# Transformer layer with linear, stick-breaking and cross attention and product-key experts

A Trainium2 kernel in raw Bass, and a series of changes to it. Each change is traced through the code, then its result is given.

The kernel runs one layer as a sequence of `nc.Block` stages, with tensors passed between them in on-chip buffers such as `h` and `act_t`. Sync streams 80 weight tiles into `w_raw`, a ring of `RAW` = 4 slots. `tile_hi` on the scalar engine and `tile_lo` then split each tile into a high and a low half in a ring of `SPLIT` = 8 slots, and `three` multiplies with these halves. The semaphores `tile_loaded`, `w_hi_done` and `w_split` order loads, splits and matmuls, while `psum_full` and the evacuation counters order the tensor engine against the readers of its banks. In the product-key stage vector picks the top keys with the generators `top` and `combine`, which `lockstep` interleaves, while gpsimd splits the later weight tiles.

## The inputs

The reference program's inputs, by name, type and shape:

~~~text
x: float32 [1, 512, 1024]
mem: float32 [1, 256, 1024]
mix_norm_g: float32 [1, 1024]
w_in: float32 [1, 1024, 3088]
gla_conv_w: float32 [1, 4, 1024]
gla_gate_w: float32 [1, 16, 256]
gla_gate_b: float32 [1, 256]
gla_out_norm_g: float32 [1, 128]
sb_out_norm_g: float32 [1, 512]
w_out: float32 [1, 1024, 1024]
xattn_norm_g: float32 [1, 1024]
mem_norm_g: float32 [1, 1024]
w_xq: float32 [1, 1024, 1024]
w_xkv: float32 [1, 1024, 2048]
w_xo: float32 [1, 1024, 1024]
ffn_norm_g: float32 [1, 1024]
peer_w_q: float32 [1, 1024, 2048]
peer_sub_keys: float32 [1, 8, 2, 128, 128]
peer_u: float32 [1, 16384, 1024]
peer_v: float32 [1, 16384, 1024]
final_norm_g: float32 [1024]
~~~

## The kernel

This version passes the check below. Parts that the changes do not touch are left out, as marked.

~~~python
from contextlib import ExitStack
import numpy as np
import concourse.bass as bass
from concourse import mybir
F32 = mybir.dt.float32
F32R = mybir.dt.float32r
U32 = mybir.dt.uint32
ALU = mybir.AluOpType
ACT = mybir.ActivationFunctionType
AX = mybir.AxisListType
P = 128
D = 1024
DC = D // P
T = 512
TB = T // P
M = 256
MB = M // P
EPS = 1e-6
GH, GDK, GDV, LOWRANK = 4, 64, 128, 16
GATE_NORM = 16.0
CONV = 4
CONV_BLOCKS = (2 * GH * GDK + GH * GDV) // P
SH, SD = 8, 64
XH, XD = 4, 256
PH, NKEYS, TOPK = 8, 128, 16
HP = 2 * PH
SLOTS = PH * TOPK
HALF = T // 2
NEG = -3.0e38
LEVELS = [64, 32, 16, 8, 4, 2, 1]
Q_CONV, Q_OG, Q_SBQ, Q_SBK, Q_SBV, Q_OUT, Q_XK, Q_XV, Q_XQ, Q_XO, Q_PQ = 0, 2, 3, 4, 5, 6, 8, 10, 12, 14, 16
NQUADS = 20
NTILES = 4 * NQUADS
RAW, SPLIT = 4, 8
V_MIX, V_XA, V_MEM, V_FFN, V_CONV, V_GATEB, V_GLAG, V_SBG = 0, 8, 16, 24, 32, 64, 66, 67
NVEC = 71
C_ID, C_ONES, C_TRI, C_IOTA16 = 0, 128, 256, 384
NCONST = 400
SOFF = [0, 512, 896, 1152]
SLEN = [512, 384, 256, 128]
STOT = 1280
# ... lines 42 to 62 left out
    def bank(self, name):
        return self.at[name] % self.banks
    def full(self, name):
        return self.base + self.at[name] + 1
    def read(self, name):
        n = self.at[name]
        return self.who[n], self.value[n]
    def before(self, name):
        n = self.at[name] - self.banks
        return None if n < 0 else (self.who[n], self.value[n])
def layer(nc, A, out, stop_after=None, probe=None):
    top = ExitStack()
    def sem(name):
        return top.enter_context(nc.semaphore(name))
    def sb(stack, name, shape, dt=F32):
        return stack.enter_context(nc.sbuf_tensor(name, shape, dt))
    psum_full = sem("psum_full")
# ... lines 80 to 87 left out
    C = Counts()
    loads = [0]
    steps = {"act": 0, "dve": 0, "pool": 0}
    chains = {"act": act_chain, "dve": dve_chain, "pool": pool_chain}
    def link(eng, who, ins):
        steps[who] += 1
        ins.then_inc(chains[who], 1)
        eng.wait_ge(chains[who], steps[who])
    psum = [top.enter_context(nc.psum_tensor(f"bank{b}", [P, 512], F32)) for b in range(8)]
# ... lines 97 to 107 left out
    h_scratch = nc.dram_tensor("h_scratch", [P, TB, D], F32, kind="Internal").ap()
    xf_scratch = nc.dram_tensor("xf_scratch", [P, 2, DC, HALF], F32, kind="Internal").ap()
# ... lines 110 to 112 left out
    def load_tile(sp, n):
        if n >= NTILES:
            return
        if n >= RAW:
            sp.wait_ge(w_split, n - RAW + 1)
        sp.dma_start(w_raw[:, n % RAW], A["w_tiles"][:, n]).then_inc(tile_loaded[n % RAW], 16)
    def load_tiles(sp, a, b):
        for n in range(a, b):
            load_tile(sp, n + RAW)
    def tile_hi(act, w, n, first):
        act.wait_ge(tile_loaded[n % RAW], 16 * (n // RAW + 1))
        if n - SPLIT >= first:
            act.wait_ge(psum_full, tile_last[n - SPLIT])
        nc.scalar.activation(w[0][:, n % SPLIT], w_raw[:, n % RAW], ACT.Identity).then_inc(w_hi_done, 1)
    def tile_lo(queue, w, n, engine=nc.vector):
        queue.wait_ge(w_hi_done, n + 1)
        engine.tensor_tensor(w[1][:, n % SPLIT], w_raw[:, n % RAW], w[0][:, n % SPLIT].bitcast(F32),
                                ALU.subtract).then_inc(w_split, 1)
    def pair(stack, name, shape):
        return sb(stack, name + "_hi", shape, F32R), sb(stack, name + "_lo", shape, F32R)
    def opened(pe, g, name):
        old = g.before(name)
        if old:
# ... lines 136 to 144 left out
        def _(sp):
            for t in range(TB):
                sp.dma_start(h[:, t], A["x"][:, t]).then_inc(x_block[t], 16)
            sp.dma_start(const[:], A["const"]).then_inc(small_loaded, 16)
            sp.dma_start(iota_t[:], A["iota"]).then_inc(small_loaded, 16)
            sp.dma_start(vec[:], A["vec"]).then_inc(small_loaded, 16)
            for n in range(RAW):
                load_tile(sp, n)
            sp.wait_ge(small_loaded, 48)
    loads[0] = 48
    def rsqrt_mean(dve, stack, name, var, n):
        pass
    def norm_transpose(name, src, nt, width, gain_at, dst, chunk0=0, parts=None, summed=None, loaded=None):
        nc_chunks = width // P
        stack = ExitStack()
        sq = sb(stack, name + "_sq", [P, width])
        stat = sb(stack, name + "_stat", [P, 5, nt])
        xs = sb(stack, name + "_xs", [P, nt, width])
        total = stat[:, 0, :] if summed is None else summed
        a_sum, a_sqrt, d_scaled = sem(name + "_sum"), sem(name + "_sqrt"), sem(name + "_scaled")
        a_hi, d_lo = sem(name + "_hi_done"), sem(name + "_lo_done")
        plan = [((t, c), "dve") for t in range(nt) for c in range(0, nc_chunks, 4)]
        g = Groups(C, plan)
        sums = nt if summed is None else 0
        with nc.Block() as block:
            @block.scalar
            def _(act):
                if summed is None:
                    for t in range(nt):
                        if loaded:
                            act.wait_ge(loaded[t], 16)
                        if t:
                            act.wait_ge(a_sum, t)
                        nc.scalar.activation(sq[:], src[:, t, :], ACT.Square,
                                             accum_out=stat[:, 0, t:t + 1]).then_inc(a_sum, 1)
                act.wait_ge(a_sum, sums + 1)
                nc.scalar.activation(stat[:, 2, :], stat[:, 1, :], ACT.Sqrt).then_inc(a_sqrt, 1)
                if parts:
                    for t in range(nt):
                        wait_read(act, g, (t, nc_chunks - 4))
                        cols = slice(t * P, (t + 1) * P)
                        nc.scalar.activation(parts[0][:, :, cols], dst[:, :, cols], ACT.Identity).then_inc(a_hi, 1)
            @block.vector
            def _(dve):
                if sums:
                    dve.wait_ge(a_sum, sums)
                nc.vector.tensor_scalar(stat[:, 1, :], total, 1.0 / width, EPS, ALU.mult,
                                        ALU.add).then_inc(a_sum, 1)
                dve.wait_ge(a_sqrt, 1)
                link(dve, "dve", nc.vector.reciprocal(stat[:, 2, :], stat[:, 2, :]))
                link(dve, "dve", nc.vector.tensor_tensor(stat[:, 3, :], stat[:, 2, :], stat[:, 2, :], ALU.mult))
                link(dve, "dve", nc.vector.tensor_tensor(stat[:, 3, :], stat[:, 3, :], stat[:, 1, :], ALU.mult))
                link(dve, "dve", nc.vector.tensor_scalar(stat[:, 3, :], stat[:, 3, :], -0.5, 1.5, ALU.mult, ALU.add))
                link(dve, "dve", nc.vector.tensor_tensor(stat[:, 4, :], stat[:, 3, :], stat[:, 2, :], ALU.mult))
                def scale(t):
                    nc.vector.tensor_scalar(xs[:, t, :], src[:, t, :], stat[:, 4, t:t + 1], None,
                                            ALU.mult).then_inc(d_scaled, 1)
                def low_part(t):
                    cols = slice(t * P, (t + 1) * P)
                    dve.wait_ge(a_hi, t + 1)
                    nc.vector.tensor_tensor(parts[1][:, :, cols], dst[:, :, cols], parts[0][:, :, cols].bitcast(F32),
                                            ALU.subtract).then_inc(d_lo, 1)
                scale(0)
                for t in range(nt):
                    if t + 1 < nt:
                        scale(t + 1)
                    for c in range(0, nc_chunks, 4):
                        dve.wait_ge(psum_full, g.full((t, c)))
                        gain = vec[:, gain_at + c:gain_at + c + 4].unsqueeze(2).to_broadcast([P, 4, P])
                        nc.vector.tensor_tensor(
                            dst[:, chunk0 + c:chunk0 + c + 4, t * P:(t + 1) * P],
                            psum[g.bank((t, c))][:].rearrange("p (c t) -> p c t", c=4), gain,
# ... lines 217 to 222 left out
            def _(pe):
                for t in range(nt):
                    pe.wait_ge(d_scaled, t + 1)
                    for c in range(0, nc_chunks, 4):
                        bank = opened(pe, g, (t, c))
                        for k in range(4):
                            last = nc.tensor.transpose(bank[:, k * P:(k + 1) * P],
                                                       xs[:, t, (c + k) * P:(c + k + 1) * P], ident)
                        last.then_inc(psum_full, 1)
        stack.close()
    def three(bank, lhs, rhs, start, stop):
        nc.tensor.matmul(bank, lhs(1), rhs(0), start=start, stop=False)
        nc.tensor.matmul(bank, lhs(0), rhs(1), start=False, stop=False)
        return nc.tensor.matmul(bank, lhs(0), rhs(0), start=False, stop=stop)
    def projected(pe, g, name, w, tile, x, n):
        bank = opened(pe, g, name)
        pe.wait_ge(w_split, tile + 1)
        for c in range(DC):
            last = three(bank[:, 0:n], lambda s: w[s][:, tile % SPLIT, c, :], lambda s: x[s][:, c, :], c == 0, c == DC - 1)
        last.then_inc(psum_full, 1)
    def projected_natural(pe, g, name, w, q, x, t):
        bank = opened(pe, g, name)
        pe.wait_ge(w_split, 4 * q + 4)
        e = 4 * q % SPLIT
        for c in range(DC):
# ... lines 248 to 278 left out
    with nc.Block() as block:
        @block.sync
        def _(sp):
            sp.dma_start(w_low[:], A["w_low"]).then_inc(small_loaded, 16)
            sp.dma_start(gate_w[:], A["gate_w"]).then_inc(small_loaded, 16)
            load_tiles(sp, 0, 4 * Q_OUT)
        @block.tensor
        def _(pe):
# ... lines 287 to 295 left out
            for n in range(2):
                bank = opened(pe, g, f"gate{n}")
                nc.tensor.matmul(bank[:], gate_w[:, n * P:(n + 1) * P], low[:], start=True,
                                 stop=True).then_inc(psum_full, 1)
            for n in range(4, CONV_BLOCKS):
                projected(pe, g, ("conv", n), w, n, x2, T)
# ... lines 302 to 309 left out
        def _(dve):
            for n in range(SPLIT):
                tile_lo(dve, w, n)
            for n in range(CONV_BLOCKS):
# ... lines 314 to 324 left out
                nc.vector.scalar_tensor_tensor(out=y[:, back:], in0=x[:, 0:T - back], scalar=tap(0), in1=y[:, back:],
                                               op0=ALU.mult, op1=ALU.add).then_inc(dve_evac, 1)
                tile_lo(dve, w, n + SPLIT)
            for n in range(4 * Q_SBK, 4 * Q_OUT):
                tile_lo(dve, w, n)
            for n in range(4):
                dve.wait_ge(psum_full, g.full(("sk", n)))
                nc.vector.tensor_copy(s_k[:, n, :], psum[g.bank(("sk", n))][:]).then_inc(dve_evac, 1)
            for t in range(TB):
                dve.wait_ge(psum_full, g.full(("sv", t)))
                nc.vector.tensor_copy(s_v[:, t, :], psum[g.bank(("sv", t))][:]).then_inc(dve_evac, 1)
        @block.scalar
        def _(act):
# ... lines 338 to 341 left out
            for n in range(CONV_BLOCKS):
# ... lines 343 to 347 left out
                wait_read(act, g, ("conv", n))
                nc.scalar.activation(qkv[:, n, :], conv[:, n % 2, :], ACT.Silu).then_inc(conv_silu, 1)
                tile_hi(act, w, n + SPLIT, 0)
            for t in range(TB):
                act.wait_ge(psum_full, g.full(("og", t)))
                nc.scalar.activation(og[:, t, :], psum[g.bank(("og", t))][:], ACT.Silu).then_inc(act_evac, 1)
            for n in range(4 * Q_SBK, 4 * Q_SBV):
                tile_hi(act, w, n, 0)
            for n in range(4):
                act.wait_ge(psum_full, g.full(("sq", n)))
                nc.scalar.activation(s_q[:, n, :], psum[g.bank(("sq", n))][:], ACT.Identity,
                                     scale=float(SD) ** -0.5).then_inc(act_evac, 1)
                tile_hi(act, w, 4 * Q_SBV + n, 0)
    loads[0] += 32
    stage.close()
    if probe:
        probe("proj", dict(qkv=qkv, zg=zg, og=og, s_q=s_q, s_k=s_k, s_v=s_v))
    stage = ExitStack()
    masks = sb(stage, "masks", [P, len(LEVELS) + 1, P], U32)
    cum = sb(stage, "cum", [P, 2, TB, P])
    lv_e = sb(stage, "lv_e", [P, 2, 2 * T])
    lv_q = sb(stage, "lv_q", [P, 2, 2, T])
    lv_k = sb(stage, "lv_k", [P, 2, 2, T])
# ... lines 371 to 381 left out
    NL = len(LEVELS)
    names = ["gl_mask", "gl_abs", "gl_ln", "gl_cum", "gl_diff", "gl_exp", "gl_fac", "gl_qin", "gl_kdiff",
             "gl_kexp", "gl_kdec", "gl_sq", "gl_var", "gl_sqrt", "gl_on", "gl_clear", "gl_qs", "gl_decay", "gl_scored"]
    S = {n: sem(n) for n in names}
# ... lines 386 to 395 left out
    with nc.Block() as block:
        @block.sync
        def _(sp):
            sp.dma_start(masks[:], A["masks"]).then_inc(small_loaded, 16)
        @block.scalar
        def _(act):
# ... lines 402 to 410 left out
            act.wait_ge(S["gl_kdiff"], 1)
            nc.scalar.activation(tmp[:, 2 * T:4 * T], tmp[:, 2 * T:4 * T], ACT.Exp, scale=-1.0).then_inc(S["gl_kexp"], 1)
            for x in range(GH):
                act.wait_ge(psum_full, g.full(("vt", x)))
# ... lines 415 to 436 left out
            for x in range(GH):
                act.wait_ge(psum_full, g.full(("gt", x)))
                nc.scalar.activation(act_t[:, x, :], psum[g.bank(("gt", x))][:], ACT.Identity,
                                     scale=vec[:, V_GLAG:V_GLAG + 1]).then_inc(act_evac, 1)
        @block.vector
        def _(dve):
            link(dve, "dve", nc.vector.memset(lv_k[:], 0.0))
            nc.vector.memset(lv_q[:, 1], 0.0)
            nc.vector.memset(scores[:], 0.0).then_inc(S["gl_clear"], 1)
            nc.vector.tensor_scalar(q_s[:], qkv[:, 0:2, :], float(GDK) ** -0.5, None, ALU.mult).then_inc(S["gl_qs"], 1)
            dve.wait_ge(S["gl_ln"], 1)
            zf = zg[:].rearrange("p a b -> p (a b)")
# ... lines 449 to 460 left out
            nc.vector.tensor_tensor(tmp[:, 2 * T:4 * T].rearrange("p (a c) -> p a c", c=P), cb,
                                    cb[:, :, P - 1:P].to_broadcast([P, 2 * TB, P]),
                                    ALU.subtract).then_inc(S["gl_kdiff"], 1)
            qf = lambda a: a.rearrange("p a b -> p (a b)")
            dve.wait_ge(S["gl_exp"], 1)
# ... lines 466 to 475 left out
            def diff(l):
# ... lines 477 to 481 left out
                nc.vector.tensor_tensor(e[:, :, half:], c[:, :, half:], edge, ALU.subtract)
                nc.vector.tensor_tensor(e[:, :, 0:half], edge, c[:, :, 0:half], ALU.subtract).then_inc(S["gl_diff"], 1)
            def factors(l):
                half = LEVELS[l]
# ... lines 486 to 529 left out
            link(dve, "dve", nc.vector.reduce_sum(gst[:, 0, :], tmp[:, 0:4 * T].rearrange("p (n d) -> p n d", d=GDV),
                                                  axis=AX.X))
            nc.vector.tensor_scalar(gst[:, 1, :], gst[:, 0, :], 1.0 / GDV, EPS, ALU.mult, ALU.add).then_inc(S["gl_var"], 1)
            dve.wait_ge(S["gl_sqrt"], 1)
            link(dve, "dve", nc.vector.reciprocal(gst[:, 2, :], gst[:, 2, :]))
# ... lines 535 to 539 left out
            link(dve, "dve", nc.vector.tensor_tensor(of, of, gst[:, 4, :].unsqueeze(2).to_broadcast([P, TB * GH, GDV]),
                                                     ALU.mult))
            nc.vector.tensor_tensor(o_gla[:], o_gla[:], og[:], ALU.mult).then_inc(S["gl_on"], 1)
        @block.tensor
        def _(pe):
# ... lines 545 to 595 left out
                bank = opened(pe, g, ("gt", x))
                for t in range(TB):
                    last = nc.tensor.transpose(bank[:, t * P:(t + 1) * P], o_gla[:, t, x * GDV:(x + 1) * GDV], ident)
                last.then_inc(psum_full, 1)
    loads[0] += 16
    stage.close()
    if probe:
        probe("gla", dict(act_t=act_t))
    stage = ExitStack()
    ZR, PR, WR, LC, LP = 4, 3, 2, 2, 3
    zb = sb(stage, "zb", [P, ZR, STOT])
    sp_ = sb(stage, "sp", [P, PR, STOT])
    wb = sb(stage, "wb", [P, WR, STOT])
    o_sb = sb(stage, "o_sb", [P, TB, SH * SD])
    s_names = ["sb_ln", "sb_sp", "sb_spm", "sb_arg", "sb_w", "sb_wm"]
    S = {n: sem(n) for n in s_names}
# ... lines 612 to 620 left out
    with nc.Block() as block:
        @block.tensor
        def _(pe):
            for i in range(SH + LP):
                if i < SH:
                    x, r = i // 2, slice(SD * (i % 2), SD * (i % 2) + SD)
                    for s in range(TB):
                        bank = opened(pe, g, ("z", i, s))
                        nc.tensor.matmul(bank[:, 0:SLEN[s]], s_k[r, x, s * P:(s + 1) * P], s_q[r, x, s * P:T],
                                         start=True, stop=True).then_inc(psum_full, 1)
                if LC <= i < SH + LC:
                    n = i - LC
# ... lines 633 to 672 left out
        def _(dve):
            for i in range(SH + LC):
# ... lines 675 to 679 left out
                if i >= LC:
# ... lines 681 to 683 left out
                    for s in range(TB):
                        o = slice(SOFF[s], SOFF[s] + SLEN[s])
                        dve.wait_ge(psum_full, g.full(("c", n, s)))
                        nc.vector.tensor_tensor(wb[:, n % WR, o], zb[:, n % ZR, o],
                                                psum[g.bank(("c", n, s))][:, 0:SLEN[s]],
                                                ALU.subtract).then_inc(dve_evac, 1)
                    dve.wait_ge(dve_evac, g.read(("c", n, TB - 1))[1])
                    nc.vector.engine_nop().then_inc(S["sb_arg"], 1)
                if i < SH:
                    dve.wait_ge(S["sb_ln"], i + 1)
                    nc.vector.scalar_tensor_tensor(out=sp_[:, i % PR, :], in0=zb[:, i % ZR, :], scalar=0.0,
                                                   in1=sp_[:, i % PR, :], op0=ALU.max,
                                                   op1=ALU.add).then_inc(S["sb_sp"], 1)
        @block.gpsimd
        def _(pool):
            def strict(buf, done):
                for s in range(TB):
                    piece = buf[:, SOFF[s]:SOFF[s] + P]
                    last = nc.gpsimd.affine_select(out=piece, in_=piece, compare_op=ALU.is_gt, fill=0.0, base=0,
                                                   pattern=[[1, P]], channel_multiplier=-1)
                last.then_inc(done, 1)
            for i in range(SH + LC):
                if i >= LC:
                    pool.wait_ge(S["sb_w"], i - LC + 1)
                    strict(wb[:, (i - LC) % WR, :], S["sb_wm"])
                if i < SH:
                    pool.wait_ge(S["sb_sp"], i + 1)
                    strict(sp_[:, i % PR, :], S["sb_spm"])
    norm_transpose("nsb", o_sb, TB, SH * SD, V_SBG, act_t, GH * GDV // P)
    stage.close()
    mixer.close()
    if probe:
        probe("sb", dict(act_t=act_t))
    def add_projection(name, q0):
        stage = ExitStack()
        x = pair(stage, name + "_x", [P, DC, T])
        w = pair(stage, name + "_w", [P, SPLIT, DC, P])
        x_hi_done, x_split = sem(name + "_x_hi"), sem(name + "_x_split")
        squares, squared = sb(stage, name + "_sq", [P, D]), sem(name + "_squared")
# ... lines 723 to 725 left out
        with nc.Block() as block:
            @block.sync
            def _(sp):
                load_tiles(sp, 4 * q0, 4 * q0 + 8)
            @block.tensor
            def _(pe):
                for t in range(TB):
                    pe.wait_ge(x_split, t + 1)
                    for half in range(2):
                        projected_natural(pe, g, (t, half), w, q0 + half, x, t)
            @block.scalar
            def _(act):
                for t in range(TB):
                    cols = slice(t * P, (t + 1) * P)
                    nc.scalar.activation(x[0][:, :, cols], act_t[:, :, cols], ACT.Identity).then_inc(x_hi_done, 1)
                    if t < 2:
                        for n in range(4 * t, 4 * t + 4):
                            tile_hi(act, w, 4 * q0 + n, 4 * q0)
                for t in range(TB):
                    wait_read(act, g, (t, 1))
                    if t:
                        act.wait_ge(squared, t)
                    nc.scalar.activation(squares[:], h[:, t, :], ACT.Square, accum_out=ssq[:, t:t + 1]).then_inc(squared, 1)
            @block.vector
            def _(dve):
                for t in range(TB):
                    cols = slice(t * P, (t + 1) * P)
                    dve.wait_ge(x_hi_done, t + 1)
                    nc.vector.tensor_tensor(x[1][:, :, cols], act_t[:, :, cols], x[0][:, :, cols].bitcast(F32),
                                            ALU.subtract).then_inc(x_split, 1)
                    if t < 2:
                        for n in range(4 * t, 4 * t + 4):
                            tile_lo(dve, w, 4 * q0 + n)
                for t in range(TB):
                    for half in range(2):
                        dve.wait_ge(psum_full, g.full((t, half)))
                        o = h[:, t, 512 * half:512 * half + 512]
                        nc.vector.tensor_tensor(o, o, psum[g.bank((t, half))][:], ALU.add).then_inc(dve_evac, 1)
        stage.close()
    add_projection("wout", Q_OUT)
    if probe:
        probe("h1", dict(h=h))
    xa = ExitStack()
    xk = sb(xa, "xk", [P, DC, M])
    xv = sb(xa, "xv", [P, MB, D])
    xq = sb(xa, "xq", [P, DC, T])
    stage = ExitStack()
    mem = sb(stage, "mem", [P, MB, D])
# ... lines 774 to 778 left out
        def _(sp):
            sp.dma_start(mem[:], A["mem"]).then_inc(small_loaded, 16)
            sp.wait_ge(small_loaded, loads[0] + 16)
# ... lines 782 to 791 left out
        def _(sp):
            load_tiles(sp, 4 * Q_XK, 4 * Q_XQ)
        @block.tensor
        def _(pe):
            for n in range(DC):
                projected(pe, g, ("k", n), w, 4 * Q_XK + n, m2, M)
            for q in range(2):
                for t in range(MB):
                    projected_natural(pe, g, ("v", q, t), w, Q_XV + q, m2, t)
        @block.scalar
        def _(act):
            for n in range(4 * Q_XK, 4 * Q_XQ):
                tile_hi(act, w, n, 4 * Q_XK)
        @block.vector
        def _(dve):
            for n in range(SPLIT):
                tile_lo(dve, w, 4 * Q_XK + n)
            for n in range(DC):
                dve.wait_ge(psum_full, g.full(("k", n)))
                nc.vector.tensor_copy(xk[:, n, :], psum[g.bank(("k", n))][:, 0:M]).then_inc(dve_evac, 1)
                tile_lo(dve, w, 4 * Q_XV + n)
            for half in range(2):
                for t in range(MB):
                    dve.wait_ge(psum_full, g.full(("v", half, t)))
                    nc.vector.tensor_copy(xv[:, t, 512 * half:512 * half + 512],
                                          psum[g.bank(("v", half, t))][:]).then_inc(dve_evac, 1)
# ... lines 818 to 827 left out
        def _(sp):
            load_tiles(sp, 4 * Q_XQ, 4 * Q_XO)
        @block.tensor
        def _(pe):
            for n in range(DC):
                projected(pe, g, n, w, 4 * Q_XQ + n, x2, T)
        @block.vector
        def _(dve):
            for n in range(4 * Q_XQ, 4 * Q_XO):
                tile_lo(dve, w, n)
        @block.scalar
        def _(act):
            for n in range(4 * Q_XQ, 4 * Q_XO):
                tile_hi(act, w, n, 4 * Q_XQ)
            for n in range(DC):
                act.wait_ge(psum_full, g.full(n))
                nc.scalar.activation(xq[:, n, :], psum[g.bank(n)][:], ACT.Identity).then_inc(act_evac, 1)
# ... lines 845 to 850 left out
    XSCALE = float(XD) ** -0.5
# ... lines 852 to 859 left out
    with nc.Block() as block:
# ... lines 861 to 891 left out
        def _(act):
            for i in range(XH + 1):
                if i < XH:
                    if i >= 2:
                        act.wait_ge(psum_full, g.full(("p", i - 2, MB - 1)))
                    act.wait_ge(x_max, i + 1)
                    for t in range(TB):
                        b = psum[g.bank(("s", i, t // 2))]
                        ins = nc.scalar.activation(prob[:, i % 2, t, :], b[:, (t % 2) * M:(t % 2 + 1) * M], ACT.Exp,
                                                   bias=xst[:, i, 1, t:t + 1], scale=XSCALE,
                                                   accum_out=xst[:, i, 2, t:t + 1])
                        if t % 2:
                            ins.then_inc(act_evac, 1)
                if i >= 1:
                    for m in range(MB):
                        act.wait_ge(psum_full, g.full(("p", i - 1, m)))
                        nc.scalar.activation(prob_t[:, (i - 1) % 2, m, :], psum[g.bank(("p", i - 1, m))][:],
                                             ACT.Identity).then_inc(act_evac, 1)
        @block.vector
        def _(dve):
            for i in range(XH + 1):
                if i < XH:
# ... lines 914 to 918 left out
                    link(dve, "dve", ins)
                    nc.vector.tensor_scalar(xst[:, i, 1, :], xst[:, i, 0, :], -XSCALE, None, ALU.mult).then_inc(x_max, 1)
                    wait_read(dve, g, ("s", i, 1))
                    link(dve, "dve", nc.vector.reciprocal(xst[:, i, 3, :], xst[:, i, 2, :]))
# ... lines 923 to 927 left out
                        dve.wait_ge(psum_full, g.full(("o", i - 1, c)))
                        nc.vector.tensor_copy(act_t[:, 2 * (i - 1) + c, :],
                                              psum[g.bank(("o", i - 1, c))][:]).then_inc(dve_evac, 1)
    stage.close()
    xa.close()
    add_projection("xo", Q_XO)
    if probe:
        probe("h2", dict(h=h))
    stage = ExitStack()
    x2 = pair(stage, "xf", [P, DC, T])
    norm_transpose("nffn", h, TB, D, V_FFN, act_t, parts=x2, summed=ssq[:])
    w = pair(stage, "w_pq", [P, SPLIT, DC, P])
    ROWS, RW = 10, 8
    NC = ROWS * RW
    HS = TB * TOPK
    keys = sb(stage, "keys", [P, HP, NKEYS])
    pq = sb(stage, "pq", [P, 2, T])
    ps = sb(stage, "ps", [P, 4, TB, NKEYS])
    pw = sb(stage, "pw", [P, 2, TB, NKEYS])
    top_v = sb(stage, "top_v", [P, 4, TB, TOPK])
# ... lines 948 to 968 left out
    g = Groups(C, plan)
    for n in range(HP):
        tile_last[4 * Q_PQ + n] = g.full(("q", n))
    with nc.Block() as block:
        @block.sync
        def _(sp):
            load_tiles(sp, 4 * Q_PQ, 4 * Q_PQ + SPLIT)
            sp.dma_start(keys[:], A["keys"]).then_inc(small_loaded, 16)
            load_tiles(sp, 4 * Q_PQ + SPLIT, 4 * Q_PQ + 2 * SPLIT)
            sp.dma_start(h_scratch, h[:]).then_inc(stored, 16)
            for half in range(2):
                sp.dma_start(xf_scratch[:, half], act_t[:, :, half * HALF:(half + 1) * HALF]).then_inc(stored, 16)
            load_tiles(sp, 4 * Q_PQ + 2 * SPLIT, NTILES)
            sp.wait_ge(stored, 48)
        @block.tensor
        def _(pe):
            for i in range(HP + 1):
                if i < HP:
                    projected(pe, g, ("q", i), w, 4 * Q_PQ + i, x2, T)
                if i >= 1:
                    if i == 1:
                        pe.wait_ge(small_loaded, loads[0] + 16)
                    wait_read(pe, g, ("q", i - 1))
                    bank = opened(pe, g, ("s", i - 1))
                    for t in range(TB):
                        last = nc.tensor.matmul(bank[:, t * P:(t + 1) * P], pq[:, (i - 1) % 2, t * P:(t + 1) * P],
                                                keys[:, i - 1, :], start=True, stop=True)
                    last.then_inc(psum_full, 1)
            pe.wait_ge(r_triple, 1)
            for t in range(TB):
                bank = opened(pe, g, ("t", t))
                for s in range(3):
                    last = nc.tensor.transpose(bank[:, s * P:(s + 1) * P], triple[:, t, s, :], ident)
                last.then_inc(psum_full, 1)
        @block.gpsimd
        def _(pool):
            pool.wait_ge(w_split, 4 * Q_PQ + SPLIT)
            for n in range(SPLIT, HP):
                tile_lo(pool, w, 4 * Q_PQ + n, nc.gpsimd)
        @block.scalar
        def _(act):
            for n in range(SPLIT):
                tile_hi(act, w, 4 * Q_PQ + n, 4 * Q_PQ)
            for i in range(HP + 1):
                if i < HP:
                    act.wait_ge(psum_full, g.full(("q", i)))
                    if i >= 2:
                        act.wait_ge(psum_full, g.full(("s", i - 2)))
                    nc.scalar.activation(pq[:, i % 2, :], psum[g.bank(("q", i))][:], ACT.Identity).then_inc(act_evac, 1)
                    if i + SPLIT < HP:
                        tile_hi(act, w, 4 * Q_PQ + i + SPLIT, 4 * Q_PQ)
                if i >= 1:
                    act.wait_ge(psum_full, g.full(("s", i - 1)))
                    if i >= 5:
                        act.wait_ge(r_top, i - 4)
                    nc.scalar.activation(ps[:, (i - 1) % 4], psum[g.bank(("s", i - 1))][:].rearrange(
                        "p (t n) -> p t n", t=TB), ACT.Identity).then_inc(act_evac, 1)
            act.wait_ge(r_diff, PH)
            nc.scalar.activation(triple[:, :, 2, :], triple[:, :, 2, :], ACT.Exp).then_inc(r_exp, 1)
            for t in range(TB):
                act.wait_ge(psum_full, g.full(("t", t)))
                nc.scalar.activation(slot_t[:, :, t * P:(t + 1) * P],
                                     psum[g.bank(("t", t))][:, 0:3 * P].rearrange("p (s t) -> p s t", s=3),
                                     ACT.Identity).then_inc(act_evac, 1)
        @block.vector
        def _(dve):
            def lockstep(*chains):
                chains = list(chains)
                while chains:
                    last = None
                    for chain in list(chains):
                        ins = next(chain, None)
                        if ins is None:
                            chains.remove(chain)
                        else:
                            last = ins
                    if last is not None:
                        link(dve, "dve", last)
            def one_after_another(*chains):
                for chain in chains:
                    yield from chain
            def top(i):
                wait_read(dve, g, ("s", i))
                v, n, p, q = top_v[:, i % 4], top_i[:, i % 4], ps[:, i % 4], pw[:, i % 2]
                for t in range(TB):
                    ins = nc.vector.max(v[:, t, 0:8], p[:, t, :])
                yield ins
                for t in range(TB):
                    nc.vector.max_index(n[:, t, 0:8], v[:, t, 0:8], p[:, t, :])
                    ins = nc.vector.match_replace(q[:, t, :], v[:, t, 0:8], p[:, t, :], NEG)
                yield ins
                for t in range(TB):
                    ins = nc.vector.max(v[:, t, 8:16], q[:, t, :])
                nc.vector.engine_nop().then_inc(r_top, 1)
                yield ins
                for t in range(TB):
                    ins = nc.vector.max_index(n[:, t, 8:16], v[:, t, 8:16], q[:, t, :])
                yield ins
            def combine(x):
# ... lines 1068 to 1089 left out
                nc.vector.tensor_tensor(triple[:, :, 2, x * TOPK:(x + 1) * TOPK], best[:],
                                        best[:, :, 0:1].to_broadcast([P, TB, TOPK]), ALU.subtract).then_inc(r_diff, 1)
                pf = pos[:].rearrange("p t k -> p (t k)")
                nc.vector.tensor_scalar(posx[:, 0, :], pf, 3, None, ALU.logical_shift_right)
                yield nc.vector.tensor_scalar(posx[:, 1, :], pf, RW - 1, None, ALU.bitwise_and)
                yield nc.vector.tensor_copy(posf[:], posx[:])
                row, col = posf[:, 0, :], posf[:, 1, :]
                end, shift, moved = extra[:, 0, :], extra[:, 1, :], extra[:, 2, :]
                a, b = rank[:, 0, :], rank[:, 1, :]
                nc.vector.tensor_scalar(end, row, float(ROWS - 1), None, ALU.is_equal)
                nc.vector.tensor_scalar(shift, row, 1.0, float(RW), ALU.is_equal, ALU.mult)
                yield nc.vector.tensor_scalar(a, row, -1.0, 0.0, ALU.add, ALU.max)
                yield nc.vector.tensor_tensor(moved, end, col, ALU.mult)
                nc.vector.tensor_tensor(a, a, moved, ALU.add)
                yield nc.vector.tensor_tensor(b, col, moved, ALU.subtract)
                yield nc.vector.tensor_tensor(b, b, shift, ALU.add)
                yield nc.vector.tensor_tensor(
                    picked[:], rank[:].unsqueeze(3).to_broadcast([P, 2, HS, TOPK]),
                    iota16.unsqueeze(1).unsqueeze(1).to_broadcast([P, 2, HS, TOPK]), ALU.is_equal)
                pick = picked[:].rearrange("p s (t k) a -> p (s t) k a", k=TOPK)
                yield nc.vector.tensor_tensor(
                    pick, pick, idxf[:].rearrange("p s t a -> p (s t) a").unsqueeze(2).to_broadcast(
                        [P, 2 * TB, TOPK, TOPK]), ALU.mult)
                for s in range(2):
                    ins = nc.vector.reduce_sum(triple[:, :, s, x * TOPK:(x + 1) * TOPK],
                                               picked[:, s].rearrange("p (t k) a -> p t k a", k=TOPK), axis=AX.X)
                yield ins
            for n in range(SPLIT):
                tile_lo(dve, w, 4 * Q_PQ + n)
            lockstep(one_after_another(top(0), top(1)))
            for x in range(1, PH):
                lockstep(combine(x - 1), one_after_another(top(2 * x), top(2 * x + 1)))
            lockstep(combine(PH - 1))
            dve.wait_ge(r_exp, 1)
            gate = triple[:, :, 2, :].rearrange("p t (x k) -> p t x k", k=TOPK)
            gs4 = lambda n: gs[:, n, :].rearrange("p (t x) -> p t x", x=PH)
            link(dve, "dve", nc.vector.reduce_sum(gs4(0), gate, axis=AX.X))
            link(dve, "dve", nc.vector.reciprocal(gs[:, 1, :], gs[:, 0, :]))
            nc.vector.tensor_tensor(gate, gate, gs4(1).unsqueeze(3).to_broadcast([P, TB, PH, TOPK]),
                                    ALU.mult).then_inc(r_triple, 1)
    loads[0] += 16
    stage.close()
    main.close()
    if probe:
        probe("slot", dict(slot_t=slot_t))
    peer = ExitStack()
    NB = 4
    NT, HOT = 8, 4
    G = sb(peer, "gates", [P, NKEYS, HALF])
    raw = sb(peer, "raw", [P, 4, D])
    xs_hi = sb(peer, "xs_hi", [P, DC, HALF], F32R)
# ... lines 1141 to 1153 left out
    BODIES = NKEYS // NB
    TBODIES = HALF // NT
    for half in range(2):
# ... lines 1157 to 1160 left out
        with nc.Block() as block:
            @block.sync
            def _(sp):
                sp.dma_start(x_raw, xf_scratch[:, half]).then_inc(x_loaded, 16)
            @block.vector
            def _(dve):
                def body(i, first):
                    for k in range(NT):
                        if not (first and k < HOT):
                            dve.wait_ge(hot_used, i * NT + (half * HALF + k + 1 - HOT))
                        col = lambda s: slot_t[:, s, bass.ds(i * NT + (t0 + k), 1)]
                        nc.vector.tensor_scalar(hot[:, k % HOT, 0, :], iota, col(0), None, ALU.is_equal)
                        nc.vector.tensor_scalar(hot[:, k % HOT, 1, :], iota, col(1), col(2), ALU.is_equal,
                                                ALU.mult).then_inc(hot_ready, 1)
                body(0, half == 0)
                with dve.Fori(1, TBODIES) as i:
                    body(i, False)
                dve.wait_ge(x_hi_done, half + 1)
                nc.vector.tensor_tensor(xs_lo[:], x_raw, xs_hi[:].bitcast(F32), ALU.subtract).then_inc(x_lo_done, 1)
            @block.tensor
            def _(pe):
                def body(i, first):
                    for k in range(NT):
                        if k % 4 == 0 and not first:
                            pe.wait_ge(g_read, i * 2 + (2 * half * TBODIES + k // 4 - 1))
                        pe.wait_ge(hot_ready, i * NT + (half * HALF + k + 1))
                        nc.tensor.matmul(psum[k // 4][:, k % 4 * P:(k % 4 + 1) * P], hot[:, k % HOT, 0, :],
                                         hot[:, k % HOT, 1, :], start=True, stop=True).then_inc(hot_used, 1)
                body(0, half == 0)
                with pe.Fori(1, TBODIES) as i:
                    body(i, False)
            @block.scalar
            def _(act):
                act.wait_ge(x_loaded, 16 * (half + 1))
                nc.scalar.activation(xs_hi[:], x_raw, ACT.Identity).then_inc(x_hi_done, 1)
                def body(i):
                    for b in range(2):
                        act.wait_ge(hot_used, i * NT + (half * HALF + 4 * b + 4))
                        nc.scalar.activation(G[:, :, bass.ds(i * NT + 4 * b, 4)],
                                             psum[b][:].rearrange("p (t j) -> p j t", t=4),
                                             ACT.Identity).then_inc(g_read, 1)
                body(0)
                with act.Fori(1, TBODIES) as i:
                    body(i)
# ... lines 1205 to 1213 left out
        with nc.Block() as block:
# ... lines 1215 to 1307 left out
            def _(dve):
                def u_part(i, k):
                    dve.wait_ge(u_hi_done, i * NB + (base + k + 1))
                    nc.vector.tensor_tensor(u_lo[:, k % 2], u_raw(k), u_hi[:, k % 2].bitcast(F32),
                                            ALU.subtract).then_inc(u_lo_done, 1)
                def v_part(i, k):
                    dve.wait_ge(v_hi_done, i * NB + (base + k + 1))
                    nc.vector.tensor_tensor(v_lo[:, k % 2], v_raw(k), v_hi[:, k % 2].bitcast(F32),
                                            ALU.subtract).then_inc(v_lo_done, 1)
                def weights(i, k, first=False):
                    n = lambda d: i * NB + (base + k + 1 - d)
# ... lines 1319 to 1323 left out
                    dve.wait_ge(w_mult, n(0))
                    nc.vector.tensor_copy(w_hi[:, k % 2, :], wf[:, k % 2, :]).then_inc(w_hi_done, 1)
                    dve.wait_ge(w_hi_done, n(0))
                    nc.vector.tensor_tensor(w_lo[:, k % 2, :], wf[:, k % 2, :], w_hi[:, k % 2, :].bitcast(F32),
                                            ALU.subtract).then_inc(w_ready, 1)
                u_part(0, 0)
                u_part(0, 1)
# ... lines 1331 to 1348 left out
        with nc.Block() as block:
            @block.sync
            def _(sp):
                sp.dma_start(hh, h_scratch[:, 2 * half:2 * half + 2, :]).then_inc(f_h, 16)
                sp.dma_start(gf, A["final_g"].partition_broadcast(P)).then_inc(f_g, 16)
                sp.wait_ge(f_sq, 2 * half + 2)
                sp.dma_start(out[:, 2 * half:2 * half + 2, :], hh).then_inc(stored, 16)
                sp.wait_ge(stored, 16 * (half + 4))
            @block.vector
            def _(dve):
                dve.wait_ge(f_h, 16 * (half + 1))
                for t in range(2):
                    for d in range(2):
                        o = hh[:, t, 512 * d:512 * d + 512]
                        ins = nc.vector.tensor_tensor(o, o, psum[4 + 2 * t + d][:], ALU.add)
                ins.then_inc(y_read, 1)
                dve.wait_ge(f_ss, 4 * half + 2)
                nc.vector.tensor_scalar(st[:, 1, :], st[:, 0, :], 1.0 / D, EPS, ALU.mult, ALU.add).then_inc(f_ss, 1)
# ... lines 1367 to 1377 left out
            def _(act):
                act.wait_ge(y_read, half + 1)
                for t in range(2):
                    nc.scalar.activation(sq, hh[:, t, :], ACT.Square, accum_out=st[:, 0, t:t + 1]).then_inc(f_ss, 1)
                    act.wait_ge(f_ss, 4 * half + t + 1)
                act.wait_ge(f_ss, 4 * half + 3)
                nc.scalar.activation(st[:, 2, :], st[:, 1, :], ACT.Sqrt).then_inc(f_ss, 1)
# ... lines 1385 to 1428 left out
def kernel(**inputs):
# ... lines 1430 to 1433 left out
    A = {k: nc.dram_tensor("in_" + k, v.shape, mybir.dt.from_np(v.dtype), kind="ExternalInput").ap()
         for k, v in arrays.items()}
    out = nc.dram_tensor("out_0", [P, TB, D], F32, kind="ExternalOutput").ap()
# ... lines 1437 to 1440 left out
~~~

## The check

Each version is built for the chip and then run in the instruction-level simulator with its race detector on. The run must end, and the outputs must be finite and agree with the reference within bounds. A version can fail by a data race (a PSUM bank conflict among them), a semaphore race, a deadlock, NaN or inf, wrong values, a read of memory that it has not written, or a refusal by the build. The simulator fills memory that was never written with NaN and refuses most reads of bytes that still belong to an earlier tile.

## Change 1, to the kernel above

~~~diff
--- before.py
+++ after.py
@@ -70,7 +70,7 @@
     def before(self, name):
         n = self.at[name] - self.banks
         return None if n < 0 else (self.who[n], self.value[n])
-def layer(nc, A, out, stop_after=None, probe=None):
+def layer(nc, A, out):
     top = ExitStack()
     def sem(name):
         return top.enter_context(nc.semaphore(name))
@@ -152,8 +152,6 @@
                 load_tile(sp, n)
             sp.wait_ge(small_loaded, 48)
     loads[0] = 48
-    def rsqrt_mean(dve, stack, name, var, n):
-        pass
     def norm_transpose(name, src, nt, width, gain_at, dst, chunk0=0, parts=None, summed=None, loaded=None):
         nc_chunks = width // P
         stack = ExitStack()
@@ -360,8 +358,6 @@
                 tile_hi(act, w, 4 * Q_SBV + n, 0)
     loads[0] += 32
     stage.close()
-    if probe:
-        probe("proj", dict(qkv=qkv, zg=zg, og=og, s_q=s_q, s_k=s_k, s_v=s_v))
     stage = ExitStack()
     masks = sb(stage, "masks", [P, len(LEVELS) + 1, P], U32)
     cum = sb(stage, "cum", [P, 2, TB, P])
@@ -599,8 +595,6 @@
                 last.then_inc(psum_full, 1)
     loads[0] += 16
     stage.close()
-    if probe:
-        probe("gla", dict(act_t=act_t))
     stage = ExitStack()
     ZR, PR, WR, LC, LP = 4, 3, 2, 2, 3
     zb = sb(stage, "zb", [P, ZR, STOT])
@@ -712,8 +706,6 @@
     norm_transpose("nsb", o_sb, TB, SH * SD, V_SBG, act_t, GH * GDV // P)
     stage.close()
     mixer.close()
-    if probe:
-        probe("sb", dict(act_t=act_t))
     def add_projection(name, q0):
         stage = ExitStack()
         x = pair(stage, name + "_x", [P, DC, T])
@@ -763,8 +755,6 @@
                         nc.vector.tensor_tensor(o, o, psum[g.bank((t, half))][:], ALU.add).then_inc(dve_evac, 1)
         stage.close()
     add_projection("wout", Q_OUT)
-    if probe:
-        probe("h1", dict(h=h))
     xa = ExitStack()
     xk = sb(xa, "xk", [P, DC, M])
     xv = sb(xa, "xv", [P, MB, D])
@@ -931,13 +921,12 @@
     stage.close()
     xa.close()
     add_projection("xo", Q_XO)
-    if probe:
-        probe("h2", dict(h=h))
     stage = ExitStack()
     x2 = pair(stage, "xf", [P, DC, T])
     norm_transpose("nffn", h, TB, D, V_FFN, act_t, parts=x2, summed=ssq[:])
     w = pair(stage, "w_pq", [P, SPLIT, DC, P])
     ROWS, RW = 10, 8
+    AHEAD = 4
     NC = ROWS * RW
     HS = TB * TOPK
     keys = sb(stage, "keys", [P, HP, NKEYS])
@@ -972,9 +961,8 @@
     with nc.Block() as block:
         @block.sync
         def _(sp):
-            load_tiles(sp, 4 * Q_PQ, 4 * Q_PQ + SPLIT)
             sp.dma_start(keys[:], A["keys"]).then_inc(small_loaded, 16)
-            load_tiles(sp, 4 * Q_PQ + SPLIT, 4 * Q_PQ + 2 * SPLIT)
+            load_tiles(sp, 4 * Q_PQ, 4 * Q_PQ + 2 * SPLIT)
             sp.dma_start(h_scratch, h[:]).then_inc(stored, 16)
             for half in range(2):
                 sp.dma_start(xf_scratch[:, half], act_t[:, :, half * HALF:(half + 1) * HALF]).then_inc(stored, 16)
@@ -1002,8 +990,8 @@
                 last.then_inc(psum_full, 1)
         @block.gpsimd
         def _(pool):
-            pool.wait_ge(w_split, 4 * Q_PQ + SPLIT)
-            for n in range(SPLIT, HP):
+            pool.wait_ge(w_split, 4 * Q_PQ + AHEAD)
+            for n in range(AHEAD, HP):
                 tile_lo(pool, w, 4 * Q_PQ + n, nc.gpsimd)
         @block.scalar
         def _(act):
@@ -1114,7 +1102,7 @@
                     ins = nc.vector.reduce_sum(triple[:, :, s, x * TOPK:(x + 1) * TOPK],
                                                picked[:, s].rearrange("p (t k) a -> p t k a", k=TOPK), axis=AX.X)
                 yield ins
-            for n in range(SPLIT):
+            for n in range(AHEAD):
                 tile_lo(dve, w, 4 * Q_PQ + n)
             lockstep(one_after_another(top(0), top(1)))
             for x in range(1, PH):
@@ -1130,8 +1118,6 @@
     loads[0] += 16
     stage.close()
     main.close()
-    if probe:
-        probe("slot", dict(slot_t=slot_t))
     peer = ExitStack()
     NB = 4
     NT, HOT = 8, 4
~~~

The change removes the `probe` hooks, `stop_after` and the empty `rsqrt_mean`, issues the `keys` DMA before the tile loads, and lets gpsimd take over `tile_lo` from tile `AHEAD` instead of `SPLIT`. Two things are to be checked: whether `w_split` still rises once per tile in tile order across vector and gpsimd, and whether every load, `tile_hi` and `tile_lo` wait can be met with `tile_hi` running `SPLIT` ahead.

Vector's `for n in range(AHEAD):` makes four `tile_lo` calls and raises `w_split` from 64 to 68. gpsimd starts behind `pool.wait_ge(w_split, 4 * Q_PQ + AHEAD)`, the same 68, and splits tiles 68 to 79. The Trainium skill's GPSIMD page has each core start an instruction only after its share of the one before, so these twelve complete in order. A count of n + 1 means that tile n is split, and the count ends at 80.

Sync issues `keys` without a wait, then loads tiles 68 to 79, each after the split of the tile four places earlier. Scalar's eight `tile_hi` calls before its loop use tiles up to 71, whose load needs count 68, and vector delivers that without any score group.

In iteration i scalar takes tile 72 + i. Its load needs tile 68 + i split, whose `tile_hi` came earlier. Its slot needs query group i, which scalar has just awaited. gpsimd waits on no score group, so every wait is met. The removed `if probe:` hooks and the empty function emit no instruction.

Verdict: it passes the check.

Result: the version passed the check.

## Change 2, to the kernel above

~~~diff
--- before.py
+++ after.py
@@ -159,7 +159,7 @@
         stack = ExitStack()
         sq = sb(stack, name + "_sq", [P, width])
         stat = sb(stack, name + "_stat", [P, 5, nt])
-        xs = sb(stack, name + "_xs", [P, nt, width])
+        diag = sb(stack, name + "_diag", [P, nt, P])
         total = stat[:, 0, :] if summed is None else summed
         a_sum, a_sqrt, d_scaled = sem(name + "_sum"), sem(name + "_sqrt"), sem(name + "_scaled")
         a_hi, d_lo = sem(name + "_hi_done"), sem(name + "_lo_done")
@@ -196,18 +196,15 @@
                 link(dve, "dve", nc.vector.tensor_tensor(stat[:, 3, :], stat[:, 3, :], stat[:, 1, :], ALU.mult))
                 link(dve, "dve", nc.vector.tensor_scalar(stat[:, 3, :], stat[:, 3, :], -0.5, 1.5, ALU.mult, ALU.add))
                 link(dve, "dve", nc.vector.tensor_tensor(stat[:, 4, :], stat[:, 3, :], stat[:, 2, :], ALU.mult))
-                def scale(t):
-                    nc.vector.tensor_scalar(xs[:, t, :], src[:, t, :], stat[:, 4, t:t + 1], None,
+                for t in range(nt):
+                    nc.vector.tensor_scalar(diag[:, t, :], ident, stat[:, 4, t:t + 1], None,
                                             ALU.mult).then_inc(d_scaled, 1)
                 def low_part(t):
                     cols = slice(t * P, (t + 1) * P)
                     dve.wait_ge(a_hi, t + 1)
                     nc.vector.tensor_tensor(parts[1][:, :, cols], dst[:, :, cols], parts[0][:, :, cols].bitcast(F32),
                                             ALU.subtract).then_inc(d_lo, 1)
-                scale(0)
                 for t in range(nt):
-                    if t + 1 < nt:
-                        scale(t + 1)
                     for c in range(0, nc_chunks, 4):
                         dve.wait_ge(psum_full, g.full((t, c)))
                         gain = vec[:, gain_at + c:gain_at + c + 4].unsqueeze(2).to_broadcast([P, 4, P])
@@ -226,8 +223,9 @@
                     for c in range(0, nc_chunks, 4):
                         bank = opened(pe, g, (t, c))
                         for k in range(4):
-                            last = nc.tensor.transpose(bank[:, k * P:(k + 1) * P],
-                                                       xs[:, t, (c + k) * P:(c + k + 1) * P], ident)
+                            last = nc.tensor.matmul(bank[:, k * P:(k + 1) * P],
+                                                    src[:, t, (c + k) * P:(c + k + 1) * P], diag[:, t, :],
+                                                    start=True, stop=True)
                         last.then_inc(psum_full, 1)
         stack.close()
     def three(bank, lhs, rhs, start, stop):
~~~

The change drops the scaled copy `xs` and its transposes, and instead multiplies blocks of `src` on the tensor engine by `diag`, the identity scaled by `stat[:, 4, t:t + 1]`. Two things are to be checked: whether the matmul's operand order yields the transpose with each token scaled by its own factor, and whether the wait on `d_scaled` also orders the tensor engine's reads of `src` after its writers.

The matmul takes `src[:, t, (c + k) * P:(c + k + 1) * P]` as its stationary operand and `diag[:, t, :]` as its moving one, and computes the first transposed times the second. The block holds 128 tokens on partitions. Row p of `diag` is the identity's row times token p's `stat[:, 4, t:t + 1]`. Output row f, column p is thus src[p, f] times the factor of token p. By the Trainium skill's PSUM page a starting matmul clears bits, not data, so the four matmuls fill their own 128 of 512 columns undisturbed.

`diag` has nt separate slots, each write raises `d_scaled` once, and the tensor engine awaits t + 1. Those writes follow the `stat` chain, which begins at `total`. Without `summed`, vector awaits `a_sum` at nt, after scalar's `Square` has read every block behind `loaded[t]` where given. With `summed=ssq[:]`, the sums were taken from `h` behind `wait_read(act, g, (t, 1))`. Every `d_scaled` count therefore follows a complete read of `src`, and the matmuls see finished data.

Verdict: it passes the check.

Result: the version passed the check.

## Change 3, to the kernel above

~~~diff
--- before.py
+++ after.py
@@ -1098,28 +1098,30 @@
                 a, b = rank[:, 0, :], rank[:, 1, :]
                 nc.vector.tensor_scalar(end, row, float(ROWS - 1), None, ALU.is_equal)
                 nc.vector.tensor_scalar(shift, row, 1.0, float(RW), ALU.is_equal, ALU.mult)
-                yield nc.vector.tensor_scalar(a, row, -1.0, 0.0, ALU.add, ALU.max)
-                yield nc.vector.tensor_tensor(moved, end, col, ALU.mult)
+                link(dve, "dve", nc.vector.tensor_scalar(a, row, -1.0, 0.0, ALU.add, ALU.max))
+                link(dve, "dve", nc.vector.tensor_tensor(moved, end, col, ALU.mult))
                 nc.vector.tensor_tensor(a, a, moved, ALU.add)
-                yield nc.vector.tensor_tensor(b, col, moved, ALU.subtract)
-                yield nc.vector.tensor_tensor(b, b, shift, ALU.add)
-                yield nc.vector.tensor_tensor(
+                link(dve, "dve", nc.vector.tensor_tensor(b, col, moved, ALU.subtract))
+                link(dve, "dve", nc.vector.tensor_tensor(b, b, shift, ALU.add))
+                link(dve, "dve", nc.vector.tensor_tensor(
                     picked[:], rank[:].unsqueeze(3).to_broadcast([P, 2, HS, TOPK]),
-                    iota16.unsqueeze(1).unsqueeze(1).to_broadcast([P, 2, HS, TOPK]), ALU.is_equal)
+                    iota16.unsqueeze(1).unsqueeze(1).to_broadcast([P, 2, HS, TOPK]), ALU.is_equal))
                 pick = picked[:].rearrange("p s (t k) a -> p (s t) k a", k=TOPK)
-                yield nc.vector.tensor_tensor(
+                link(dve, "dve", nc.vector.tensor_tensor(
                     pick, pick, idxf[:].rearrange("p s t a -> p (s t) a").unsqueeze(2).to_broadcast(
-                        [P, 2 * TB, TOPK, TOPK]), ALU.mult)
+                        [P, 2 * TB, TOPK, TOPK]), ALU.mult))
                 for s in range(2):
                     ins = nc.vector.reduce_sum(triple[:, :, s, x * TOPK:(x + 1) * TOPK],
                                                picked[:, s].rearrange("p (t k) a -> p t k a", k=TOPK), axis=AX.X)
-                yield ins
+                link(dve, "dve", ins)
             for n in range(SPLIT):
                 tile_lo(dve, w, 4 * Q_PQ + n)
-            lockstep(one_after_another(top(0), top(1)))
-            for x in range(1, PH):
-                lockstep(combine(x - 1), one_after_another(top(2 * x), top(2 * x + 1)))
-            lockstep(combine(PH - 1))
+            for i in range(HP):
+                if i + SPLIT < HP:
+                    tile_lo(dve, w, 4 * Q_PQ + i + SPLIT)
+                top(i)
+                if i % 2:
+                    combine(i // 2)
             dve.wait_ge(r_exp, 1)
             gate = triple[:, :, 2, :].rearrange("p t (x k) -> p t x k", k=TOPK)
             gs4 = lambda n: gs[:, n, :].rearrange("p (t x) -> p t x", x=PH)
~~~

The change replaces the later yields of `combine` with `link`, and replaces the `lockstep` calls with a loop that calls `tile_lo`, `top(i)` and `combine(i // 2)` directly. Two things are to be checked: whether the bare calls of `top` and `combine` emit their instructions, and whether each tile from `SPLIT` on is split exactly once, with one increment of `w_split`, given the gpsimd block.

`top` still contains `yield ins`, and `combine` keeps `yield nc.vector.tensor_copy(posf[:], posx[:])`, so both are generator functions. The bare calls `top(i)` and `combine(i // 2)` only build generator objects. No body runs, no `max` is emitted and `r_top` never rises. Scalar would stop for good at `act.wait_ge(r_top, i - 4)`, but it meets that line only in iteration i = 5.

Vector splits tiles 64 to 71 and then, through `tile_lo(dve, w, 4 * Q_PQ + i + SPLIT)`, tiles 72 to 79. The gpsimd block still runs `for n in range(SPLIT, HP):` over the same eight tiles. Its `pool.wait_ge(w_split, 4 * Q_PQ + SPLIT)` covers only vector's first eight splits.

For tile 72 both engines await the same `w_hi_done` count, which scalar supplies at i = 0, and both write slot 0 of `w[1]`. Nothing orders one write after the other, so the low half is raced on well before i = 5. Each such tile also raises `w_split` twice, which lets sync refill `w_raw` before a split has read it.

Verdict: it fails with a data race.

Result: the version failed with a data race.

~~~text
RaceCondition: Single-core race (core 0)
WRITE(w_pq_lo) without proper synchronization with prior op WRITE(w_pq_lo) which is DVE instruction #451, but this WRITE is only synchronized with DVE instructions through #450.
Prior Instruction I-5014 : DVE TensorTensor wait:S[w_tile_hi]>=73 out=[dt.float32r@w_pq_lo_set:[[8192, 128], [1, 1024]]] in=[dt.float32@w_raw_set:[[4096, 128], [1, 1024]], dt.float32@w_pq_hi_set:[[8192, 128], [1, 1024]]] op=AluOpType.subtract  update:S[w_tile_split]++1
Current Instruction I-4838 :  PL TensorTensor wait:S[w_tile_hi]>=73 out=[dt.float32r@w_pq_lo_set:[[8192, 128], [1, 1024]]] in=[dt.float32@w_raw_set:[[4096, 128], [1, 1024]], dt.float32@w_pq_hi_set:[[8192, 128], [1, 1024]]] op=AluOpType.subtract  update:S[w_tile_split]++1
~~~

## Change 4, on top of change 1

~~~diff
--- before.py
+++ after.py
@@ -995,7 +995,7 @@
                 tile_lo(pool, w, 4 * Q_PQ + n, nc.gpsimd)
         @block.scalar
         def _(act):
-            for n in range(SPLIT):
+            for n in range(AHEAD):
                 tile_hi(act, w, 4 * Q_PQ + n, 4 * Q_PQ)
             for i in range(HP + 1):
                 if i < HP:
@@ -1003,8 +1003,8 @@
                     if i >= 2:
                         act.wait_ge(psum_full, g.full(("s", i - 2)))
                     nc.scalar.activation(pq[:, i % 2, :], psum[g.bank(("q", i))][:], ACT.Identity).then_inc(act_evac, 1)
-                    if i + SPLIT < HP:
-                        tile_hi(act, w, 4 * Q_PQ + i + SPLIT, 4 * Q_PQ)
+                    if i + AHEAD < HP:
+                        tile_hi(act, w, 4 * Q_PQ + i + AHEAD, 4 * Q_PQ)
                 if i >= 1:
                     act.wait_ge(psum_full, g.full(("s", i - 1)))
                     if i >= 5:
~~~

The change makes the scalar engine run `tile_hi` `AHEAD` tiles before its loop and then `AHEAD` tiles ahead inside it, instead of `SPLIT`. Two things are to be checked: whether the score groups `("s", i)` that the scalar engine awaits between `tile_hi` calls can complete without later tiles, the `keys` load included, and whether each `tile_hi` overwrites its slot only after the matmuls that read it.

In iteration i scalar awaits query group i, runs `tile_hi` for tile 68 + i while i < 12, and then awaits score group i - 1. The tensor engine issues that group right after `projected(pe, g, ("q", i), w, 4 * Q_PQ + i, x2, T)`, so it needs tile 64 + i split. For i < 4 that `tile_hi` precedes the loop and vector splits the tile. For later i it ran in iteration i - 4, and gpsimd, released at count 68, splits the tile. The load of tile 68 + i needs only the split of tile 64 + i. `keys` is sync's first DMA in this block and has no wait. No awaited score group depends on a tile that scalar issues afterwards.

Tiles 68 to 71 go into slots 4 to 7, which hold no earlier tile of this stage. From tile 72 on, `act.wait_ge(psum_full, tile_last[n - SPLIT])` names query group i - 4, and scalar has already awaited group i. gpsimd's write of `w[1]` follows through `w_hi_done`, so both halves are replaced only after their matmuls.

Verdict: it passes the check.

Result: the version passed the check.

## Change 5, on top of change 4

~~~diff
--- before.py
+++ after.py
@@ -990,8 +990,8 @@
                 last.then_inc(psum_full, 1)
         @block.gpsimd
         def _(pool):
-            pool.wait_ge(w_split, 4 * Q_PQ + AHEAD)
-            for n in range(AHEAD, HP):
+            pool.wait_ge(w_split, 4 * Q_PQ + SPLIT)
+            for n in range(SPLIT, HP):
                 tile_lo(pool, w, 4 * Q_PQ + n, nc.gpsimd)
         @block.scalar
         def _(act):
~~~

The change makes the gpsimd block wait for `w_split` at `4 * Q_PQ + SPLIT` and start its `tile_lo` calls at tile `SPLIT` instead of `AHEAD`. Two things are to be checked: whether the vector block's `tile_lo` calls bring `w_split` to the count that gpsimd awaits, and whether vector and gpsimd together write the low half of every tile that `projected` reads.

Vector's loop is `for n in range(AHEAD):`, so its `tile_lo` calls make the first four splits of the stage and stop. gpsimd's first line, `pool.wait_ge(w_split, 4 * Q_PQ + SPLIT)`, asks for eight. Its own first split, of tile 72, stands behind that line. The four missing increments have no engine to make them, and gpsimd never starts.

Vector covers tiles 64 to 67 and gpsimd 72 to 79, so tiles 68 to 71 belong to neither. Scalar writes their high halves in iterations 0 to 3, but no low half follows. The tensor engine reaches query 4, tile 68, and stops at `pe.wait_ge(w_split, tile + 1)`, which wants the fifth split. Sync wants the same fifth split before it loads tile 72.

Scalar then stands at i = 4 awaiting query group 4, and score group 3, which the tensor engine issues after that query, never reaches `top(3)`. Everyone depends on a fifth split, gpsimd holds the only remaining `tile_lo` calls, and gpsimd waits for the eighth. The block cannot end.

Verdict: it deadlocks.

Result: the version deadlocked.

~~~text
DeadlockException: Deadlock detected!
simulate(): machine quiescent with 52 timeline(s) still parked — deadlock:
  core 0 I-4291: parked on SemWait { wait: SyncWait { sync_type: semaphore, id: 111, ant_name: Some("w_tile_split"), wait_mode: sem_ge_imm, wait_value: Some(69), wait_reg: None }, receive_overhead_ns: 0 }
  core 0 I-4429: parked on DeviceAcquire { device: Engine { engine: PE, component: WAIT_STAGE }, role: OTHER, parts: DeviceParts { mask: 65535, mode: 0 } }
  core 0 I-4429: parked on SemWait { wait: SyncWait { sync_type: semaphore, id: 111, ant_name: Some("w_tile_split"), wait_mode: sem_ge_imm, wait_value: Some(69), wait_reg: None }, receive_overhead_ns: 29 }
  core 0 I-4430: parked on DeviceAcquire { device: Engine { engine: PE, component: WAIT_STAGE }, role: OTHER, parts: DeviceParts { mask: 65535, mode: 0 } }
[cut]
~~~
